# Sharing the expert weight sums between ScalarE, VectorE and GpSimd, and pre-adding the latent squares on VectorE

A Trainium2 kernel in raw Bass, reviewed for correctness before it was run.

## The reference

~~~python
import jax, jax.numpy as jnp
from jax import lax
import numpy as np
D_MODEL = 1024
BATCH = 1
SEQ = 128
DEPTH = 2
DEC_BATCH = 1
DEC_SEQ = 128
PAST_LEN = 128
GRID_W = 64
N_HEADS = 4
QK_NOPE = 128
QK_ROPE = 64
V_DIM = 128
Q_LORA = 384
KV_LORA = 256
POOL_W = 512
POOL_GROUPS = 4
POOL_WINDOWS = (2, 4, 8, 16)
POOL_CH = POOL_W // POOL_GROUPS
D_MIX = N_HEADS * V_DIM + POOL_W
D_IN = Q_LORA + KV_LORA + QK_ROPE + POOL_W
D_FF = 2816
N_EXPERTS = 8
TOP_K = 2
D_FF_EXPERT = 3584
N_DENSE = (DEPTH + 1) // 2
N_MOE = DEPTH // 2
ROPE_BASE = 10000.0
EPS = 1e-6
Q_BLOCK = 128
kernel_name = "hymba_mla_pool_prefix_dit_step"
def rmsnorm(x, g):
    xf = x.astype(jnp.float32)
    y = xf * lax.rsqrt(jnp.mean(xf * xf, axis=-1, keepdims=True) + EPS)
    return (y * g.astype(jnp.float32)).astype(x.dtype)
def ada_params(cond, w_ada, b_ada):
    m = jax.nn.silu(cond) @ w_ada + b_ada
    return jnp.split(m[..., None, :], 6, axis=-1)
def modulate(h, shift, scale):
    return h * (1.0 + scale) + shift
def rope_2d_tables(n_tok):
    t = jnp.arange(n_tok)
    rows = (t // GRID_W).astype(jnp.float32)
    cols = (t % GRID_W).astype(jnp.float32)
    half = QK_ROPE // 2
    freqs = ROPE_BASE ** (-jnp.arange(0, half, 2, dtype=jnp.float32) / half)
    ang_r = rows[:, None] * freqs
    ang_c = cols[:, None] * freqs
    ang = jnp.concatenate([ang_r, ang_r, ang_c, ang_c], axis=-1)
    return jnp.cos(ang), jnp.sin(ang)
def rotate_half_axial(x):
    xr = x.reshape(x.shape[:-1] + (2, 2, QK_ROPE // 4))
    return jnp.concatenate([-xr[..., 1:, :], xr[..., :1, :]], axis=-2).reshape(x.shape)
def apply_rope(x, cos, sin):
    xf = x.astype(jnp.float32)
    return (xf * cos + rotate_half_axial(xf) * sin).astype(x.dtype)
def mixer_inputs(h, w_in, q_norm_g, kv_norm_g, w_uq):
    b, s, _ = h.shape
    proj = h @ w_in
    cq, ckv_raw, kpe, u = jnp.split(proj, [Q_LORA, Q_LORA + KV_LORA, Q_LORA + KV_LORA + QK_ROPE], axis=-1)
    q = (rmsnorm(cq, q_norm_g) @ w_uq).reshape(b, s, N_HEADS, QK_NOPE + QK_ROPE)
    ckv = rmsnorm(ckv_raw, kv_norm_g)
    return q[..., :QK_NOPE], q[..., QK_NOPE:], ckv, kpe, u
def expand_kv(ckv, w_ukv):
    b, s, _ = ckv.shape
    kv = (ckv @ w_ukv).reshape(b, s, N_HEADS, QK_NOPE + V_DIM)
    return kv[..., :QK_NOPE], kv[..., QK_NOPE:]
def mla_attend(q_nope, q_pe, k_nope, k_pe, v):
    b, sq = q_nope.shape[:2]
    nb = sq // Q_BLOCK
    scale = (QK_NOPE + QK_ROPE) ** -0.5
    def block(qs):
        qn, qp = qs
        s = (jnp.einsum('bqhd,bkhd->bhqk', qn, k_nope, preferred_element_type=jnp.float32)
             + jnp.einsum('bqhr,bkr->bhqk', qp, k_pe, preferred_element_type=jnp.float32))
        p = jax.nn.softmax(s * scale, axis=-1).astype(v.dtype)
        return jnp.einsum('bhqk,bkhd->bqhd', p, v)
    def to_blocks(t):
        return t.reshape((b, nb, Q_BLOCK) + t.shape[2:]).swapaxes(0, 1)
    o = lax.map(block, (to_blocks(q_nope), to_blocks(q_pe)))
    return o.swapaxes(0, 1).reshape(b, sq, N_HEADS * V_DIM)
def multiscale_pool(u):
    b, s, _ = u.shape
    ug = u.reshape(b, s, POOL_GROUPS, POOL_CH).astype(jnp.float32)
    cs = jnp.concatenate([jnp.zeros((b, 1, POOL_GROUPS, POOL_CH), jnp.float32), jnp.cumsum(ug, axis=1)], axis=1)
    t = jnp.arange(s)
    outs = []
    for g, w in enumerate(POOL_WINDOWS):
        lo = jnp.maximum(t - w // 2, 0)
        hi = jnp.minimum(t + w // 2, s)
        cnt = (hi - lo).astype(jnp.float32)[None, :, None]
        outs.append((cs[:, hi, g] - cs[:, lo, g]) / cnt - ug[:, :, g])
    return jnp.stack(outs, axis=2).astype(u.dtype)
def mixer_output(attn, u, w_pool, pool_scale, w_out):
    b, s = attn.shape[:2]
    pooled = jnp.einsum('bsgc,gcd->bsgd', multiscale_pool(u), w_pool).reshape(b, s, POOL_W) * pool_scale
    return jnp.concatenate([attn, pooled], axis=-1) @ w_out
def swiglu(h, w_gate, w_up, w_down):
    return (jax.nn.silu(h @ w_gate) * (h @ w_up)) @ w_down
def moe_swiglu(h, w_router, we_gate, we_up, we_down):
    b, s, d = h.shape
    x = h.reshape(b * s, d)
    logits = (x @ w_router).astype(jnp.float32)
    top_v, top_i = lax.top_k(logits, TOP_K)
    top_w = jax.nn.softmax(top_v, axis=-1)
    gates = jnp.sum(jax.nn.one_hot(top_i, N_EXPERTS, dtype=jnp.float32) * top_w[..., None], axis=1).astype(h.dtype)
    y = jnp.zeros_like(x)
    for e in range(N_EXPERTS):
        y = y + gates[:, e:e + 1] * swiglu(x, we_gate[e], we_up[e], we_down[e])
    return y.reshape(b, s, d)
def channel_mixer(l, h, ffn_w_gate, ffn_w_up, ffn_w_down, moe_w_router, moe_w_gate, moe_w_up, moe_w_down):
    j = l // 2
    if l % 2 == 0:
        return swiglu(h, ffn_w_gate[j], ffn_w_up[j], ffn_w_down[j])
    return moe_swiglu(h, moe_w_router[j], moe_w_gate[j], moe_w_up[j], moe_w_down[j])
def setup_inputs(seed: int = 0) -> dict:
    key = jax.random.key(seed)
    ks = iter(jax.random.split(key, 32))
    f32 = jnp.float32
    def nrm(shape, fan_in, mult=1.0):
        return jax.random.normal(next(ks), shape, f32) * (mult * fan_in ** -0.5)
    def gain(shape):
        return 1.0 + 0.02 * jax.random.normal(next(ks), shape, f32)
    return {
        "x_prompt": jax.random.normal(next(ks), (BATCH, SEQ, D_MODEL), f32),
        "x_sample": jax.random.normal(next(ks), (DEC_BATCH, DEC_SEQ, D_MODEL), f32),
        "c": jax.random.normal(next(ks), (DEC_BATCH, D_MODEL), f32),
        "cache_ckv": jax.random.normal(next(ks), (DEC_BATCH, DEPTH, PAST_LEN, KV_LORA), f32),
        "cache_kpe": jax.random.normal(next(ks), (DEC_BATCH, DEPTH, PAST_LEN, QK_ROPE), f32),
        "c_ctx": jax.random.normal(next(ks), (D_MODEL,), f32),
        "norm1_g": gain((DEPTH, D_MODEL)),
        "norm2_g": gain((DEPTH, D_MODEL)),
        "w_ada": nrm((DEPTH, D_MODEL, 6 * D_MODEL), D_MODEL, 0.5),
        "b_ada": 0.02 * jax.random.normal(next(ks), (DEPTH, 6 * D_MODEL), f32),
        "w_in": nrm((DEPTH, D_MODEL, D_IN), D_MODEL),
        "q_norm_g": gain((DEPTH, Q_LORA)),
        "kv_norm_g": gain((DEPTH, KV_LORA)),
        "w_uq": nrm((DEPTH, Q_LORA, N_HEADS * (QK_NOPE + QK_ROPE)), Q_LORA),
        "w_ukv": nrm((DEPTH, KV_LORA, N_HEADS * (QK_NOPE + V_DIM)), KV_LORA),
        "w_pool": nrm((DEPTH, POOL_GROUPS, POOL_CH, POOL_CH), POOL_CH),
        "pool_scale": gain((DEPTH, POOL_W)),
        "w_out": nrm((DEPTH, D_MIX, D_MODEL), D_MIX),
        "ffn_w_gate": nrm((N_DENSE, D_MODEL, D_FF), D_MODEL),
        "ffn_w_up": nrm((N_DENSE, D_MODEL, D_FF), D_MODEL),
        "ffn_w_down": nrm((N_DENSE, D_FF, D_MODEL), D_FF),
        "moe_w_router": nrm((N_MOE, D_MODEL, N_EXPERTS), D_MODEL),
        "moe_w_gate": nrm((N_MOE, N_EXPERTS, D_MODEL, D_FF_EXPERT), D_MODEL),
        "moe_w_up": nrm((N_MOE, N_EXPERTS, D_MODEL, D_FF_EXPERT), D_MODEL),
        "moe_w_down": nrm((N_MOE, N_EXPERTS, D_FF_EXPERT, D_MODEL), D_FF_EXPERT),
        "final_norm_g": gain((D_MODEL,)),
    }
def reference(x_prompt, x_sample, c, cache_ckv, cache_kpe, c_ctx,
              norm1_g, norm2_g, w_ada, b_ada, w_in, q_norm_g, kv_norm_g, w_uq, w_ukv,
              w_pool, pool_scale, w_out, ffn_w_gate, ffn_w_up, ffn_w_down,
              moe_w_router, moe_w_gate, moe_w_up, moe_w_down, final_norm_g):
    n_lat = x_sample.shape[1]
    cos, sin = rope_2d_tables(n_lat)
    xc, xl = x_prompt, x_sample
    new_ckv, new_kpe = [], []
    for l in range(DEPTH):
        sh1, sc1, g1, sh2, sc2, g2 = ada_params(c_ctx, w_ada[l], b_ada[l])
        h = modulate(rmsnorm(xc, norm1_g[l]), sh1, sc1)
        q_nope, q_pe, ckv, kpe, u = mixer_inputs(h, w_in[l], q_norm_g[l], kv_norm_g[l], w_uq[l])
        k_nope, v = expand_kv(ckv, w_ukv[l])
        attn = mla_attend(q_nope, q_pe, k_nope, kpe, v)
        xc = xc + g1 * mixer_output(attn, u, w_pool[l], pool_scale[l], w_out[l])
        h = modulate(rmsnorm(xc, norm2_g[l]), sh2, sc2)
        xc = xc + g2 * channel_mixer(l, h, ffn_w_gate, ffn_w_up, ffn_w_down,
                                     moe_w_router, moe_w_gate, moe_w_up, moe_w_down)
        new_ckv.append(ckv)
        new_kpe.append(kpe)
        sh1, sc1, g1, sh2, sc2, g2 = ada_params(c, w_ada[l], b_ada[l])
        h = modulate(rmsnorm(xl, norm1_g[l]), sh1, sc1)
        q_nope, q_pe, ckv_lat, kpe_lat, u = mixer_inputs(h, w_in[l], q_norm_g[l], kv_norm_g[l], w_uq[l])
        q_pe = apply_rope(q_pe, cos[:, None, :], sin[:, None, :])
        kpe_lat = apply_rope(kpe_lat, cos, sin)
        ckv_all = jnp.concatenate([ckv_lat, cache_ckv[:, l].astype(ckv_lat.dtype)], axis=1)
        kpe_all = jnp.concatenate([kpe_lat, cache_kpe[:, l].astype(kpe_lat.dtype)], axis=1)
        k_nope, v = expand_kv(ckv_all, w_ukv[l])
        attn = mla_attend(q_nope, q_pe, k_nope, kpe_all, v)
        xl = xl + g1 * mixer_output(attn, u, w_pool[l], pool_scale[l], w_out[l])
        h = modulate(rmsnorm(xl, norm2_g[l]), sh2, sc2)
        xl = xl + g2 * channel_mixer(l, h, ffn_w_gate, ffn_w_up, ffn_w_down,
                                     moe_w_router, moe_w_gate, moe_w_up, moe_w_down)
    y_prompt = rmsnorm(xc, final_norm_g)
    y_sample = rmsnorm(xl, final_norm_g)
    new_ckv_arr = jnp.stack(new_ckv, axis=1)
    new_kpe_arr = jnp.stack(new_kpe, axis=1)
    return (y_prompt, y_sample, new_ckv_arr, new_kpe_arr)
_drawn_inputs = setup_inputs
def setup_inputs(seed=0):
    import zlib
    import numpy as np
    out = dict(_drawn_inputs(seed))
    spreads = {}
    factors = {'cache_kpe': 3.466,
     'norm1_g': 2.874,
     'norm2_g': 3.145,
     'q_norm_g': 7.433,
     'kv_norm_g': 2.89,
     'pool_scale': 5.742,
     'final_norm_g': 2.796}
    for name, (base, spread) in spreads.items():
        noise = np.random.default_rng([zlib.crc32(name.encode()), seed]).standard_normal(out[name].shape)
        drawn = base * np.exp(spread * noise) if base else spread * noise
        out[name] = __import__('jax').numpy.asarray(drawn.astype(out[name].dtype))
    for name, factor in factors.items():
        out[name] = (out[name] * factor).astype(out[name].dtype)
    return out
~~~

## The kernel before

This version passed the check below.

Parts that the change does not touch are left out, as marked.

~~~python
import itertools
import numpy as np
import concourse.bass as bass
from concourse import mybir
from contextlib import ExitStack
D = 1024
T = 128
DEPTH = 2
PAST = 128
GRID_W = 64
NH = 4
NOPE = 128
ROPE = 64
VD = 128
QL = 384
KL = 256
POOL_WINDOWS = (2, 4, 8, 16)
NG = len(POOL_WINDOWS)
POOL_W = 512
FF = 2816
NE = 8
FE = 3584
EPS = 1e-6
ROPE_BASE = 10000.0
KD = D // 128
KQ = QL // 128
KK = KL // 128
N2 = 2 * T
ADA = 6 * D
ADA_CHUNK = 512
ADA_COLS = 4 * ADA_CHUNK
ADA_GROUPS = ADA // ADA_COLS
ADA_ITEMS = KD * ADA_GROUPS
FC = 256
FSTEPS = FF // FC
SLOTS = 7
SLOT = 2048
PIECE = 1024
PIECES = 7
CAP = 96
ROUNDS = -(-N2 // CAP)
E_WIDTH = (512, 384)
E_COL = (0, 2048)
NSTEP = len(E_WIDTH)
SG = CAP // 32
assert sum(4 * w for w in E_WIDTH) == FE
GATE_BANKS, UP_BANKS = (0, 1, 2), (3, 4, 5)
DOWN = ((0, 0, 0, 6, 0), (0, 1, 0, 6, 1), (0, 2, 0, 6, 2), (0, 2, 1, 6, 3),
        (1, 0, 0, 6, 0), (1, 1, 0, 6, 1), (1, 2, 0, 6, 2), (1, 2, 1, 6, 3),
        (0, 0, 1, 7, 0), (0, 1, 1, 7, 1), (1, 0, 1, 7, 2), (1, 1, 1, 7, 3))
G_ORDER = ((0, 1, 2), (2, 0, 1))
DOWN_PLACE = {"m1": (5, 2), "m2": (6, 0), "m3": (7, 0), "m4": (6, 1), "m5": (7, 1), "m6": (7, 3), "m7": (5, 3),
              "h0a": (5, 0), "h0b": (6, 3), "h0c": (6, 2), "h1a": (5, 1), "h1b": (7, 2)}
DOWN_TURNS = (("m2", "m5", "m1", "m6", "m3", "m4", "h0c", "m7", "h0a", "h1a", "h1b"),
              ("h0b", "m2", "m5", "m1", "m6", "m3", "m4", "h1b", "m7", "h0a", "h1a"),
              ("m1", "h0b", "m2", "m5", "h1b", "m6", "m3", "m4", "h1b", "m7", "h0a"),
              ("m5", "m1", "m6", "m2", "m4", "h0c", "m7", "m3", "h1a", "h1b", "h0b"))
BLOCKS = sum(E_WIDTH) // 64
DOWN_ORDER = [(n, x, name) for n in range(BLOCKS) for x, name in enumerate(DOWN_TURNS[n % 4])]
DOWN_BEGINS = {next((n, x) for n, x, b in DOWN_ORDER if b == a) for a in DOWN_PLACE}
DOWN_ENDS = {max((n, x) for n, x, b in DOWN_ORDER if b == a) for a in DOWN_PLACE}
W_SUMS = 3
W_PLACES = 4
H_BLOCKS = 8
ROWS_BANK_FIRST = 5
GATHER_BANK = 0
FIRST_BANK = 6
TOGETHER = 4
GROUPS = {0: (1, 2, 3), 3: (4, 5, 6, 7)}
def gathers_before(e, rnd):
    if rnd:
        return 1 + 2 * len(GROUPS) + NE * (rnd - 1) + e + 1
    return 1 + 2 * sum(e >= group[0] for group in GROUPS.values())
COMBINE = ((0, 0, 6), (1, 0, 7), (0, 1, 6), (1, 1, 7))
COMBINE_END = ((0, 0, 0), (1, 0, 1), (0, 1, 2), (1, 1, 3))
PLACES_BANKS = (6, 7)
ROWS_KEPT = CAP * (NE - 1)
def combines_before(k):
    return k - (NE - 1)
X_BANK = {(0, 0): 4, (1, 0): 7, (0, 1): 1, (1, 1): 2}
GATE_BANK = {(0, 0): 3, (0, 1): 5, (1, 0): 6, (1, 1): 0}
SUMS = (0, 3, 5, 5, 7)
PAD = 8
TP = T + 2 * PAD
C_ID, C_ROT, C_COS, C_SIN, C_TRI, C_IOTA, C_CNT = (128 * i for i in range(7))
C_COLS = C_CNT + NG * 128
V_BADA, V_N1, V_N2 = 0, 96, 112
V_FIN, V_PS, V_QG, V_KG, V_CC, V_C = (128 + i for i in (0, 8, 16, 22, 26, 34))
V_B_ROWS = 42
def constants():
# ... lines 91 to 105 left out
    out[:, C_COS:C_COS + 128] = np.tile(np.cos(ang), (2, 1))
    out[:, C_SIN:C_SIN + 128] = np.tile(np.sin(ang), (2, 1))
# ... lines 108 to 113 left out
DIRECT = ("cache", "uq", "ukv", "pool", "ada")
IN_COLS = ((0, 256), (256, 512), (512, QL + KL + ROPE), (704, 960), (960, 1216))
HALF_COLS = ((0, 512), (512, QL + KL + ROPE), (704, 1216))
HK = KD // 2
HALF_PIECE = (0, 0, 1, 1, 2, 3, 4, 4, 5, 5)
HALF_OFFSET = (0, 128, 0, 128, 0, 0, 0, 128, 0, 128)
HALF_PIECES = 6
IN_LAST, IN_LATENTS = (5, 4), (4, 2)
FIRST_ITEMS = KD // 2
ADA_PLACES = {
# ... lines 124 to 126 left out
ADA_BEGIN = dict(zip(ADA_PLACES, itertools.accumulate(ADA_PLACES.values(), initial=0)))
assert sum(ADA_PLACES.values()) == DEPTH * ADA_ITEMS
ROWS_BANK = 6
TURNED_BANK = (7, 7, 7, 7, 7, 5)
SCORES_BANK = (4, 5, 2, 3)
POOL_BANK = (0, 1)
HEADS_BANK = (5, 4)
OUT_BANK = (7, 1, 0, 3)
TURNED_P = (0, 4, 2, 3)
SPLIT_AHEAD = (2, 4)
# ... lines 137 to 160 left out
STREAM = stream()
ITEM = {x: n for n, x in enumerate(STREAM)}
# ... lines 163 to 172 left out
TRANSFERS = {"cache": 3}
_count = [0] * SLOTS
ARRIVED = []
# ... lines 176 to 178 left out
DIRECT_USED = {("cache", 0): 1, ("uq", 0): 2, ("uq", 1): 2, ("pool", 0): 3, ("ukv", 0): 4}
# ... lines 180 to 182 left out
EXPERT = expert_items()
E_ITEM = {x: i for i, x in enumerate(EXPERT)}
E_ITEMS = len(EXPERT)
ESLOTS = 14
RING = ESLOTS * SLOT
E_SIZE = [SLOT if what == "d" else 4 * E_WIDTH[s] for what, s, _ in EXPERT]
E_BEGIN = [sum(E_SIZE[:i]) for i in range(E_ITEMS)]
E_TURNS = sum(E_SIZE) // RING
assert sum(E_SIZE) == E_TURNS * RING
assert all(a // RING == (a + n - 1) // RING for a, n in zip(E_BEGIN, E_SIZE))
E_PLACE = [a % RING for a in E_BEGIN]
E_FIRST = sum(a < RING for a in E_BEGIN)
assert E_BEGIN[:E_FIRST] == [SLOT * i for i in range(E_FIRST)]
E_SECOND = [i for i in range(1, E_ITEMS) if E_PLACE[i - 1] // SLOT == E_PLACE[i] // SLOT]
def arrival(i):
    return ESLOTS + E_SECOND.index(i) if i in E_SECOND else E_PLACE[i] // SLOT
E_SEM = [arrival(i) for i in range(E_ITEMS)]
SEMS = max(E_SEM) + 1
# ... lines 201 to 204 left out
E_ARRIVED = [16 * sum(E_SEM[x] == E_SEM[i] for x in range(i + 1)) for i in range(E_ITEMS)]
E_PER_SEM = [16 * E_SEM.count(x) for x in range(SEMS)]
MOE_ARRIVED = _count + [0] * (SEMS - SLOTS)
def program(nc, ins, consts, y_prompt, y_sample, new_ckv, new_kpe, y_rows):
# ... lines 209 to 212 left out
    ALU = mybir.AluOpType
    ACT = mybir.ActivationFunctionType
    AX = mybir.AxisListType
    SCALE = float(NOPE + ROPE) ** -0.5
    ctx = ExitStack()
    with ctx:
# ... lines 219 to 223 left out
        def sem(name):
            return ctx.enter_context(nc.semaphore(name))
# ... lines 226 to 301 left out
        P = P1[:, :, :, :].bitcast(f32)
        token_rows_at = place_at[0]
        PT = sb("PT", 128, NE, 2, 128, dt=f32r)
# ... lines 305 to 332 left out
        h_s4 = (hm[:, :, 384:384 + 16 * n0].rearrange("p a (j t) -> p a j t", t=32), sg[:, :, 384:384 + 32 * n1 // SG].rearrange("p a (j t) -> p a j t", t=32))
        def quarters(n):
            w = ering[:, E_PLACE[E_ITEM["d", 0, 0] + n]:E_PLACE[E_ITEM["d", 0, 0] + n] + SLOT].rearrange("p (r n) -> p r n", r=2)
            return w[:, 0, 0:512], w[:, 0, 512:1024], w[:, 1, 0:512], w[:, 1, 512:1024]
        def arrived_quarters(eng, k, n):
            i = E_ITEM["d", 0, 0] + n
            eng.wait_ge(in_slot[E_SEM[i]], k * E_PER_SEM[E_SEM[i]] + (MOE_ARRIVED[E_SEM[i]] + E_ARRIVED[i]))
# ... lines 340 to 342 left out
        ps = ctx.enter_context(nc.psum_tensor("ps", [128, 8, 512], f32))
# ... lines 344 to 348 left out
        vecT_done, vecT_ready, ident_in = sem("vecT_done"), sem("vecT_ready"), sem("ident_in")
        xT_done, x_ready = sem("xT_done"), sem("x_ready")
        silu_ready, ada_used = sem("silu_ready"), sem("ada_used")
        mrow_ready, modT_done, mod_ready, amod_ready = (sem(x) for x in ("mrow_ready", "modT_done", "mod_ready", "amod_ready"))
        sums_ready, pool_sums_ready = sem("sums_ready"), sem("pool_sums_ready")
        sq_ready, ss_done, rt_ready, rs_ready, rs_done = (sem(x) for x in ("sq_ready", "ss_done", "rt_ready", "rs_ready", "rs_done"))
        rqk_ready, rqk_done = sem("rqk_ready"), sem("rqk_done")
        normed, h_ready, h_last_ready = sem("normed"), sem("h_ready"), sem("h_last_ready")
        hxh_ready, hx_ready = sem("hxh_ready"), sem("hx_ready")
        rows_first_ready, mod_first_turned, mod_first_ready, amod_first_ready = (sem(x) for x in ("rows_first_ready", "mod_first_turned", "mod_first_ready", "amod_first_ready"))
        hxh_first_ready, hx_begun = sem("hxh_first_ready"), sem("hx_begun")
        cacheT_ready, kv_done = sem("cacheT_ready"), sem("kv_done")
        u_ready, sqqk_ready, ssqk_done, kpe_rot_done = (sem(x) for x in ("u_ready", "sqqk_ready", "ssqk_done", "kpe_rot_done"))
        rtqk_ready, qkvn_ready, kpe_ready = (sem(x) for x in ("rtqk_ready", "qkvn_ready", "kpe_ready"))
        qraw_ready, qpe_rot_done, qpe_ready = (sem(x) for x in ("qraw_ready", "qpe_rot_done", "qpe_ready"))
        k_ready, v_ready, s_done, nmx_ready, p_ready, pn_ready = (sem(x) for x in ("k_ready", "v_ready", "s_done", "nmx_ready", "p_ready", "pn_ready"))
        pT_done, pT_low_ready, pT_high_ready, o_done, oh_ready, ol_ready = (sem(x) for x in ("pT_done", "pT_low_ready", "pT_high_ready", "o_done", "oh_ready", "ol_ready"))
        pool_ready, pooledh_ready, pooledl_ready = (sem(x) for x in ("pool_ready", "pooledh_ready", "pooledl_ready"))
        kv_outT_done, kv_out_ready, stored = (sem(x) for x in ("kv_outT_done", "kv_out_ready", "stored"))
        fsg_ready, fh_ready, fxh_ready, fx_ready, ffn_done = (sem(x) for x in ("fsg_ready", "fh_ready", "fxh_ready", "fx_ready", "ffn_done"))
        h2T_done, h2_ready, logits_done, sel_ready, rank_done = (sem(x) for x in ("h2T_done", "h2_ready", "logits_done", "sel_ready", "rank_done"))
        e1_ready, top2_ready = sem("e1_ready"), sem("top2_ready")
        h2h_ready, h2l_ready = sem("h2h_ready"), sem("h2l_ready")
        P_ready, PT_done, PT_first_ready, PT_last_ready = (sem(x) for x in ("P_ready", "PT_done", "PT_first_ready", "PT_last_ready"))
        now_ready = sem("now_ready")
        xt_done, xt_first_ready, xt_last_ready = sem("xt_done"), sem("xt_first_ready"), sem("xt_last_ready")
        gate_done, gate_first_ready, gate_last_ready = sem("gate_done"), sem("gate_first_ready"), sem("gate_last_ready")
        over_ready, shift_ready = sem("over_ready"), sem("shift_ready")
        eg_done, eu_done, esg_ready, eh_ready, eT_ready = (sem(x) for x in ("eg_done", "eu_done", "esg_ready", "eh_ready", "eT_ready"))
        Y_even_ready, Y_ready, Yh_ready, Yl_ready = sem("Y_even_ready"), sem("Y_ready"), sem("Yh_ready"), sem("Yl_ready")
        cmb_done, gated_ready = sem("cmb_done"), sem("gated_ready")
        Y_first_end, Y_last_end, Y_added_end = (sem(x) for x in ("Y_first_end", "Y_last_end", "Y_added_end"))
        Y_row_even, Y_row_ready, Y_row_stored = sem("Y_row_even"), sem("Y_row_ready"), sem("Y_row_stored")
        h_sums_ready = sem("h_sums_ready")
        wsum_ready, wsum_used, wdif_ready = (sem(x) for x in ("wsum_ready", "wsum_used", "wdif_ready"))
        rows_in = [sem(f"rows_in{b}") for b in range(2)]
        rows_weighed, rows_added = sem("rows_weighed"), sem("rows_added")
        cmb_end = sem("cmb_end")
        yss_ready, yrt_ready, yrs_ready, y_ready = sem("yss_ready"), sem("yrt_ready"), sem("yrs_ready"), sem("y_ready")
        gat_half = sem("gat_half")
        gat_done, xg_first_ready, xg_last_ready = sem("gat_done"), sem("xg_first_ready"), sem("xg_last_ready")
        dve_step, act_step, pool_step = sem("dve_step"), sem("act_step"), sem("pool_step")
        ident = cst[:, C_ID:C_ID + 128]
        class Steps:
            def __init__(self, eng, semaphore):
                self.eng, self.sem, self.n = eng, semaphore, 0
            def __call__(self, instruction):
# ... lines 396 to 438 left out
        def _(sp):
# ... lines 440 to 449 left out
            for n, (kind, l, j) in enumerate(STREAM):
# ... lines 451 to 466 left out
                elif kind == "ukv":
                    sp.dma_start(slot(n, KK, NH * (NOPE + VD)), w["ukv"][l]).then_inc(s, 16)
                elif kind == "ada" and l == 0 and j < KD:
                    half, k = divmod(j, FIRST_ITEMS)
# ... lines 471 to 498 left out
            def together(i):
                n = 3 if i + 2 == E_ITEM["d", 0, 0] else 2 if EXPERT[i][0] == "g" else 1
                return list(range(i, i + n))
            def load_all(e, begin, end, used):
                i = begin
                while i < end:
                    items = together(i)
                    sp.wait_ge(pieces_used, used + (MP0 + max(before_in_place(x) for x in items)))
                    for x in items:
                        load(e, x)
# ... lines 509 to 519 left out
            for i in range(E_FIRST):
# ... lines 521 to 525 left out
                else:
                    sp.wait_ge(pieces_used, MP0)
                load(0, i)
            experts(0)
# ... lines 530 to 542 left out
        def _(pool):
            step = Steps(pool, pool_step)
            nc.gpsimd.memset(silu_c[:, :, :], 0.0).then_inc(cleared, 1)
            nc.gpsimd.memset(eps[:, :], EPS)
            nc.gpsimd.memset(ones[:, :], 1.0).then_inc(cleared, 1)
            pool.wait_ge(xT_done, 1)
            nc.gpsimd.memset(up, 0.0).then_inc(cleared, 1)
# ... lines 550 to 552 left out
            for l in range(DEPTH):
                pool.wait_ge(u_ready, l + 1)
                src = up
                for g, w in enumerate(POOL_WINDOWS):
# ... lines 557 to 567 left out
                    if g == NG - 1:
                        last.then_inc(pool_ready, 1)
                    else:
                        step(last)
                    src = dst
                if l == 0:
                    for r in (1, 2):
                        pool.wait_ge(sq_ready, 4 * 2 + r + 1)
                        if r > 1:
                            pool.wait_ge(pool_sums_ready, r - 1)
                        nc.gpsimd.tensor_tensor(sq[:, 0:2, :], sq[:, 0:2, :], sq[:, 2 * r:2 * r + 2, :], ALU.add).then_inc(pool_sums_ready, 1)
            pool.wait_ge(h2_ready, 4)
            for k in range(NE - 1):
                pool.wait_ge(Y_row_ready, 1 + 2 * k)
                for n in range(BLOCKS):
                    t = BLOCKS * k + n
                    arrived_quarters(pool, k, n)
                    if n >= 2:
                        pool.wait_ge(pieces_used, k * E_ITEMS + (MP0 + E_ITEM["d", 0, 0] + n - 1))
                    b11, b12, b21, b22 = quarters(n)
                    nc.gpsimd.tensor_tensor(wdif[:, t % 2, :], b22, b12, ALU.subtract).then_inc(wdif_ready, 1)
            pool.wait_ge(Y_row_stored, 16 * NE)
            for j in range(2):
                for b in range(2):
                    if j:
# ... lines 593 to 596 left out
        def _(act):
            step = Steps(act, act_step)
            A = nc.scalar.activation
# ... lines 600 to 605 left out
            split = [0]
            def upto(q_end):
                for q in range(split[0], min(q_end, MP0)):
                    n = next(n for n in range(N0) if PIECE0[n + 1] > q)
# ... lines 610 to 612 left out
                    if q >= PIECES:
                        act.wait_ge(pieces_used, q - PIECES + 1)
                    raw = raw_piece(n, half)
                    A(next(halves(q, raw)), raw, ACT.Copy).then_inc(high_ready, 1)
                    split[0] = q + 1
            AHEAD = PIECES - 1
# ... lines 619 to 744 left out
            for c in range(FSTEPS):
                upto(min(end("gate", 0, c) + AHEAD, within("gate", 0, c)))
                act.wait_ge(pieces_used, end("gate", 0, c))
                if c >= 2:
                    act.wait_ge(fh_ready, c - 1)
# ... lines 750 to 754 left out
                if c >= 2:
                    act.wait_ge(pieces_used, end("down", 0, c - 2))
                A(fx[:, c % 2, :, 0, :], fh[:, c % 2, :].rearrange("p (k t) -> p k t", t=N2), ACT.Copy).then_inc(fxh_ready, 1)
            mixer(1)
# ... lines 759 to 769 left out
            act.wait_ge(e1_ready, 1)
            A(stat[:, 28:29], stat[:, 24:25], ACT.Silu).then_inc(esg_ready, 1)
            act.dma_start(fin, ins["final_norm_g"].rearrange("(o n) -> o n", o=1).to_broadcast([128, D])).then_inc(small_in, 16)
            def take_xg(n, bank=GATHER_BANK):
# ... lines 774 to 781 left out
                    for m in range(4):
                        last = A(xg[:, 4 * turn + m, group[0] % TOGETHER:group[-1] % TOGETHER + 1, :],
                                 ps[:, GATHER_BANK + m, 0:len(group) * CAP].rearrange("p (e t) -> p e t", t=CAP), ACT.Copy)
                        if m % 2:
                            last.then_inc((xg_first_ready, xg_last_ready)[m // 2], 1)
            def take_Y_row(k):
                A(Yt[:, :], ps[:, ROWS_BANK_FIRST, :], ACT.Copy).then_inc(Y_row_even, 1)
                act.wait_ge(Y_row_even, 2 * k - 1)
                A(Y_a[0:32, :], Yt[64:96, :], ACT.Copy)
                A(Y_b[64:96, :], Yt[32:64, :], ACT.Copy).then_inc(Y_row_even, 1)
                act.wait_ge(Y_row_ready, 1 + 2 * k)
                act.dma_start(y_rows[CAP * (k - 1):CAP * k, :], Y_row[0:CAP, :]).then_inc(Y_row_stored, 16)
            def take_Y(n):
                A(Yh[0:CAP, 0:512], ps[0:CAP, 6, :], ACT.Copy).then_inc(Yh_ready, 1)
                A(Yt[0:64, :], ps[0:64, 7, :], ACT.Copy).then_inc(Y_even_ready, 1)
                A(Yh[64:CAP, 512:1024], ps[96:128, 6, :], ACT.Copy).then_inc(Yh_ready, 1)
                act.wait_ge(Y_ready, n)
                A(Yh[0:64, 512:1024], Yt[0:64, :], ACT.Copy).then_inc(Yh_ready, 1)
            def experts(rnd):
                if rnd:
                    act.wait_ge(pieces_used, NE * rnd * E_ITEMS + MP0)
                    take_Y(combines_before(NE * rnd))
                take_xg(gathers_before(0, rnd), GATHER_BANK if rnd else FIRST_BANK)
                if rnd == 0:
                    act.wait_ge(h2_ready, 4)
# ... lines 807 to 809 left out
                    act.dma_start(y_rows[ROWS_KEPT:ROWS_KEPT + 1, :], Y_row[0:1, :]).then_inc(Y_row_stored, 16)
                def expert(e, begins=False, ends=False):
                    k = e + NE * rnd
                    if not begins:
                        act.wait_ge(pieces_used, k * E_ITEMS + MP0)
                        if rnd:
                            take_Y(combines_before(k))
                        else:
                            take_Y_row(k)
                    for turn in range(2) if begins and rnd else ():
                        act.wait_ge(PT_done, 2 * rnd + turn)
                        A(PT[0:CAP, 4 * turn:4 * turn + 2, :, :], ps[0:CAP, PLACES_BANKS[0], :].rearrange("p (e b t) -> p e b t", e=2, b=2), ACT.Copy).then_inc(PT_first_ready, 1)
                    for s, width in enumerate(E_WIDTH):
                        for j, g in enumerate(G_ORDER[s]):
                            act.wait_ge(eg_done, (k * NSTEP + s) * SG + (j + 1))
                            A(sg[:, g, 0:width], ps[:, GATE_BANKS[g], 0:width], ACT.Silu).then_inc(esg_ready, 1)
                    if rnd:
                        if not ends:
                            take_xg(gathers_before(e + 1, rnd))
                    elif e in GROUPS:
                        take_group(GROUPS[e])
                expert(0, begins=True)
                if rnd == 0:
                    for e in range(1, NE - 1):
                        expert(e)
                else:
                    with act.Fori(1, NE - 1) as e:
                        expert(e)
                expert(NE - 1, ends=True)
            experts(0)
            act.wait_ge(over_ready, 1)
            more = act.value_load(over[0:1, 0:1])
            with act.If(more > 0):
                for rnd in range(1, ROUNDS):
                    experts(rnd)
                act.wait_ge(pieces_used, NE * ROUNDS * E_ITEMS + MP0)
            A(stat[:, 30:31], eps[:, 0:1], ACT.Sqrt)
            act.wait_ge(pieces_used, NE * E_ITEMS + MP0)
            A(Yt[0:64, :], ps[0:64, 7, :], ACT.Copy).then_inc(Y_row_even, 1)
            A(Y_whole[64:CAP, 512:1024], ps[96:128, 6, :], ACT.Copy).then_inc(Y_last_end, 1)
# ... lines 850 to 863 left out
        def _(dve):
            step = Steps(dve, dve_step)
            V = nc.vector
            split = [0]
            AHEAD = PIECES - 1
            def upto(q_end):
                for q in range(split[0], min(q_end, MP0)):
                    n = next(n for n in range(N0) if PIECE0[n + 1] > q)
                    raw = raw_piece(n, q - PIECE0[n])
                    hi, lo = halves(q, raw)
                    dve.wait_ge(high_ready, q + 1)
                    V.tensor_tensor(lo, raw, hi, ALU.subtract).then_inc(low_ready, 1)
                    split[0] = q + 1
            dve.wait_ge(xT_done, 1)
# ... lines 878 to 906 left out
            def norm_b(t, halves_too=True):
# ... lines 908 to 913 left out
                if halves_too:
                    dve.wait_ge(h_ready, t + 1)
                    step(V.tensor_copy(hx[:, 0:4, 0, :], hT[:, 0:4, :]))
                    for q in range(2):
                        if q:
                            dve.wait_ge(hxh_ready, t + 1)
                        x = slice(4 * q, 4 * q + 4)
                        V.tensor_tensor(hx[:, x, 1, :], hT[:, x, :], hx[:, x, 0, :], ALU.subtract).then_inc(hx_ready, 1)
            def take_mod(m):
                l, j = divmod(m, ADA_GROUPS)
# ... lines 924 to 950 left out
            def norm_b_first(half):
# ... lines 952 to 962 left out
                step(V.tensor_copy(hx[:, x, 0, :], hT[:, x, :]))
                V.tensor_tensor(hx[:, x, 1, :], hT[:, x, :], hx[:, x, 0, :], ALU.subtract).then_inc(hx_begun, 1)
            def lows_of_last(half):
                x = slice(4 * half + 2, 4 * half + 4)
                dve.wait_ge((hxh_first_ready, hxh_ready)[half], 1)
                V.tensor_tensor(hx[:, x, 1, :], hT[:, x, :], hx[:, x, 0, :], ALU.subtract).then_inc(hx_ready, 1)
            def take_cache(l):
                dve.wait_ge(direct_used, 4 * l + DIRECT_USED["cache", 0])
                if l:
                    dve.wait_ge(pieces_used, end("down", 0, FSTEPS - 1))
                V.tensor_copy(ckvT[:, :, 2 * T:], ps[:, 3, 0:2 * PAST].rearrange("p (k t) -> p k t", k=KK))
                V.tensor_copy(kpeT[:, 2 * T:], ps[:, 3, 2 * PAST:3 * PAST]).then_inc(cacheT_ready, 1)
# ... lines 975 to 993 left out
                    last = V.scalar_tensor_tensor(x, src(k, b), mod[:, l, 24 * i + 16 + k, b:b + 1], x, ALU.mult, ALU.add)
                if k % 2:
                    last.then_inc(x_ready, 1)
                if k == KD - 1:
                    dve.wait_ge(x_ready, 4 * (2 * l + i + 2))
            def mixer(l):
                if l:
                    upto(min(first("in", l, 0) + AHEAD, within("down", 0, FSTEPS - 1)))
                    take_amod(l, 0)
                    norm_a(2 * l)
                    norm_b(2 * l)
                    take_cache(l)
                upto(min(end("in", l, IN_LAST[l]) + AHEAD, within("in", l, IN_LAST[l])))
                dve.wait_ge(pieces_used, end("in", l, IN_LAST[l]))
                dve.wait_ge(cleared, 3)
                if l:
                    dve.wait_ge(pool_ready, l)
                for i in range(2):
                    last = V.tensor_copy(up[:, 2 * i:2 * i + 2, :, PAD:PAD + T], ps[:, 4 + i, :].rearrange("p (g b t) -> p g b t", g=2, b=2))
                last.then_inc(u_ready, 1)
                dve.wait_ge(rtqk_ready, l + 1)
                V.reciprocal(rtqk[:, :], rtqk[:, :]).then_inc(rqk_ready, 1)
                dve.wait_ge(consts_in, 16)
                dve.wait_ge(kpe_rot_done, l + 1)
                V.tensor_copy(kpeT[:, 0:T], kpe_raw[:, 0:T])
                V.tensor_tensor(kpeT[:, T:2 * T], kpe_raw[:, T:2 * T], cst[:, C_COS:C_COS + T], ALU.mult)
# ... lines 1020 to 1068 left out
                for i in range(2):
                    dve.wait_ge(oh_ready, 2 * l + i + 1)
                    V.tensor_tensor(hx[:, 2 * i:2 * i + 2, 1, :], ps[:, HEADS_BANK[i], :].rearrange("p (h t) -> p h t", h=2), hx[:, 2 * i:2 * i + 2, 0, :], ALU.subtract).then_inc(ol_ready, 1)
                for j in range(4):
                    upto(min(end("out", l, j) + AHEAD, within("out", l, j)))
                    if j > 1:
                        add_squares(2 * l + 1, (j - 1,))
                    dve.wait_ge(pieces_used, end("out", l, j))
                    for m in (2 * j, 2 * j + 1):
                        residual(l, 0, m, lambda k, b: ps[:, OUT_BANK[k // 2], (k % 2) * N2 + b * T:(k % 2) * N2 + (b + 1) * T])
# ... lines 1079 to 1082 left out
            for c in range(FSTEPS):
                if c == 0:
                    upto(end("up", 0, c))
                upto(min(end("up", 0, c) + AHEAD, within("up", 0, c)))
                dve.wait_ge(pieces_used, end("up", 0, c))
                dve.wait_ge(fsg_ready, c + 1)
                V.tensor_tensor(fh[:, c % 2, :], fsg[:, c % 2, :], ps[:, 1, :], ALU.mult).then_inc(fh_ready, 1)
                dve.wait_ge(fxh_ready, c + 1)
                dve.wait_ge(fh_ready, c + 1)
                V.tensor_tensor(fx[:, c % 2, :, 1, :], fh[:, c % 2, :].rearrange("p (k t) -> p k t", t=N2), fx[:, c % 2, :, 0, :], ALU.subtract).then_inc(fx_ready, 1)
                if c == 1:
                    take_mod(3)
# ... lines 1095 to 1097 left out
            for k in range(KD):
                if k % 2 == 0 and k < KD - 2:
                    dve.wait_ge(ffn_done, k // 2 + 1)
                elif k == KD - 2:
                    dve.wait_ge(pieces_used, end("down", 0, FSTEPS - 1))
                residual(0, 1, k, lambda k, b: ps[:, 2 + k // 2, (k % 2) * N2 + b * T:(k % 2) * N2 + (b + 1) * T])
            mixer(1)
# ... lines 1105 to 1175 left out
            def take_Y_row(k):
                dve.wait_ge(pieces_used, k * E_ITEMS + MP0)
                dve.wait_ge(Y_row_even, 2 * k - 1)
                u2 = Y_b[96:128, :]
# ... lines 1180 to 1187 left out
                V.tensor_tensor(Y_row[0:CAP, 512:1024], ps[0:CAP, 7, :], Y_b[0:CAP, :], ALU.add).then_inc(Y_row_ready, 1)
            def sum_weights(k, n, j):
                at = W_SUMS * (BLOCKS * k + n) + j
                b11, b12, b21, b22 = quarters(n)
                before = wsum[:, (at - 1) % W_PLACES, :]
                if j == 0:
                    arrived_quarters(dve, k, n)
                else:
                    dve.wait_ge(wsum_ready, at)
                if at >= W_PLACES:
                    dve.wait_ge(wsum_used, at - W_PLACES + 1)
                x, y = ((b12, b11), (b22, before), (b21, before))[j]
                V.tensor_tensor(wsum[:, at % W_PLACES, :], x, y, ALU.subtract).then_inc(wsum_ready, 1)
            def sum_hidden(s, j):
                a11, a12, a21, a22 = (hidden(s, g, odd) for g in range(2) for odd in range(2))
                if j == 0:
                    V.tensor_tensor(h_s3[s], a11, a21, ALU.subtract)
                elif j == 1:
                    step(V.tensor_tensor(a21, a21, a22, ALU.add))
                elif j == 2:
                    step(V.tensor_tensor(h_s2[s], a21, a11, ALU.subtract))
                else:
                    split = dict(a=(2, SG)[s])
                    parts = (x.rearrange("p (a j) t -> p a j t", **split) for x in (a12, h_s2[s]))
                    V.tensor_tensor(h_s4[s], *parts, ALU.subtract).then_inc(h_sums_ready, 1)
            def add_rows():
                for j in range(2):
# ... lines 1215 to 1223 left out
            def add_Y(e, n, copied=True):
# ... lines 1225 to 1227 left out
                dve.wait_ge(Yh_ready, 3 * n - 2)
                V.tensor_tensor(Yl[0:CAP, 0:512], ps[0:CAP, 6, :], Yh[0:CAP, 0:512], ALU.subtract).then_inc(Yl_ready, 1)
                dve.wait_ge(Y_even_ready, n)
                V.tensor_tensor(Yt[0:64, :], ps[64:128, 7, :], Yt[0:64, :], ALU.add).then_inc(Y_ready, 1)
# ... lines 1232 to 1234 left out
                dve.wait_ge(Yh_ready, 3 * n)
                V.tensor_tensor(Yl[0:64, 512:1024], Yt[0:64, :], Yh[0:64, 512:1024], ALU.subtract).then_inc(Yl_ready, 1)
            def weigh(e, n, r, combined=cmb_done, weighted=gated_ready, places=COMBINE):
                b, half, bank = places[r]
# ... lines 1239 to 1253 left out
            def experts(rnd):
# ... lines 1255 to 1261 left out
                if rnd == 0:
                    for b in range(2):
                        dve.wait_ge(h2h_ready, b + 1)
                        V.tensor_tensor(h2l[:, b, :], h2[:, b, :], h2h[:, b, :], ALU.subtract).then_inc(h2l_ready, 1)
                    find_rows()
                    weigh_tokens()
                    dve.wait_ge(stored, 32 * DEPTH)
                def expert(e, begins=False, ends=False):
                    k = e + NE * rnd
                    if begins and not rnd:
# ... lines 1272 to 1284 left out
                    for s, width in enumerate(E_WIDTH):
                        for j, g in enumerate(G_ORDER[s]):
                            n = (k * NSTEP + s) * SG
                            dve.wait_ge(esg_ready, n + (j + 2))
                            if j < SG - 1:
                                dve.wait_ge(eu_done, (k * NSTEP + s) * (SG - 1) + (j + 1))
                            else:
                                dve.wait_ge(pieces_used, k * E_ITEMS + (MP0 + E_ITEM["u", s, KD - 1] + 1))
                            turn = SG * s + j
                            if turn >= 2 or not begins or rnd:
                                dve.wait_ge(eT_ready, k * NSTEP * SG + (turn - 1))
                            V.tensor_tensor(hm[:, turn % 2, 0:width], sg[:, g, 0:width], ps[:, UP_BANKS[g], 0:width], ALU.mult).then_inc(eh_ready, 1)
                            dve.wait_ge(eh_ready, n + (j + 1))
                            V.transpose(eT[s][:, g, :, :].rearrange("p (n o) t -> p n o t", o=2),
# ... lines 1299 to 1362 left out
        def _(pe):
# ... lines 1364 to 1453 left out
            def project(out, q, order, waits=None):
                hi, lo = piece(q, KD)
                for n, k in enumerate(order):
# ... lines 1457 to 1461 left out
                    last = mm(out, lo[:, k, :], xh, start=False, stop=n == KD - 1)
                last.then_inc(pieces_used, 1)
            def project_out(l, m, pooled):
                hi, lo = piece(first("out", l, m // 2) + m % 2, KD)
# ... lines 1466 to 1473 left out
                if not pooled:
                    last.then_inc(pieces_used, 1)
            def half_bank(bank, half):
                return ps[:, bank, half * N2:(half + 1) * N2]
            def project_half(half, i, bank, side):
# ... lines 1479 to 1494 left out
                if i == 9 or HALF_PIECE[i + 1] != HALF_PIECE[i]:
                    last.then_inc(pieces_used, 1)
            def direct(out, ws, x):
                for k, w in enumerate(ws):
                    last = mm(out, w, x[:, k, :], start=k == 0, stop=k == len(ws) - 1)
                return last
            def mixer(l):
# ... lines 1502 to 1521 left out
                                pe.wait_ge(cacheT_ready, 1)
                            project_half(half, i, bank, side)
                            if half == 0:
                                if 2 <= i < 2 + FIRST_ITEMS:
                                    first_mod_rows(range(FIRST_ITEMS + i - 2, FIRST_ITEMS + i - 1))
                                if i == 6:
                                    turn_first(1)
                else:
                    for i, (bank, side) in enumerate(blocks):
                        if i == 3:
                            pe.wait_ge(cacheT_ready, l + 1)
                        project(half_bank(bank, side), first("in", l, 0) + i, range(KD), (4 * l + 1) if i == 0 else None)
                pe.wait_ge(sqqk_ready, l + 1)
                for m in range(KQ + KK):
                    for b in range(2):
                        a = 2 * (m >= KQ) + b
                        last = mm(ps[:, 1, a:a + 1], sqqk[:, m, b * T:(b + 1) * T], ones[:, 0:1], start=m == 0 and b == 0, stop=m in (KQ - 1, KQ + KK - 1), skip_group_check=True)
                last.then_inc(ssqk_done, 1)
                pe.wait_ge(consts_in, 16)
                rot = cst[:, C_ROT:C_ROT + 128]
                mm(ps[:, 2, 0:T], rot, kpe_raw[:, T:], start=True, stop=True).then_inc(kpe_rot_done, 1)
                beside = items_at("latents", l)
                mod_rows(beside[:len(beside) - 4])
                pe.wait_ge(rqk_ready, l + 1)
                for a in range(4):
                    last = mm(ps[:, 3, a * 128:(a + 1) * 128], rtqk[:, a:a + 1].to_broadcast([128, 128]), ident, start=True, stop=True)
                last.then_inc(rqk_done, 1)
                mod_rows(beside[-4:-2])
                pe.wait_ge(qkvn_ready, l + 1)
                pe.wait_ge(u_ready, l + 1)
                w0 = slot(arrived("uq", l, 0), 2, NH * (NOPE + ROPE))
                w1 = slot(arrived("uq", l, 1), 1, NH * (NOPE + ROPE))
# ... lines 1554 to 1918 left out
OVER_LIMIT = float(CAP)
_INS = ["x_prompt", "x_sample", "c", "cache_ckv", "cache_kpe", "c_ctx", "norm1_g", "norm2_g", "w_ada", "b_ada", "w_in",
        "q_norm_g", "kv_norm_g", "w_uq", "w_ukv", "w_pool", "pool_scale", "w_out", "ffn_w_gate", "ffn_w_up", "ffn_w_down",
        "moe_w_router", "moe_w_gate", "moe_w_up", "moe_w_down", "final_norm_g"]
_OUTS = [(1, T, D), (1, T, D), (1, DEPTH, T, KL), (1, DEPTH, T, ROPE)]
def kernel(**inputs):
# ... lines 1925 to 1929 left out
    for name in _INS:
        a = np.ascontiguousarray(inputs[name])
        arrays[f"in_{name}"] = a
        aps[name] = nc.dram_tensor(f"in_{name}", a.shape, f32, kind="ExternalInput").ap()
    arrays["in_constants"] = constants()
    consts = nc.dram_tensor("in_constants", (128, C_COLS), f32, kind="ExternalInput").ap()
    outs = [nc.dram_tensor(f"out_{i}", s, f32, kind="ExternalOutput").ap() for i, s in enumerate(_OUTS)]
    y_rows = nc.dram_tensor("y_rows", (ROWS_KEPT + 1, D), f32, kind="Internal").ap()
# ... lines 1938 to 1941 left out
~~~

## The change

For experts 1, 2, 4, 5 and 6 of the first round, ScalarE copies one operand of each weight sum after the expert's first four into a free PSUM bank. VectorE then takes only one input from SBUF and does not contend with GpSimd's weight differences. For experts 0 and 3, whose banks 0 to 3 hold the gathers, VectorE computes the differences itself and GpSimd skips them. Separately, VectorE adds the squares of the query and key latents across chunks, so that TensorE needs four one-column matmuls instead of ten.

~~~diff
--- before.py
+++ after.py
@@ -60,14 +60,17 @@
 DOWN_BEGINS = {next((n, x) for n, x, b in DOWN_ORDER if b == a) for a in DOWN_PLACE}
 DOWN_ENDS = {max((n, x) for n, x, b in DOWN_ORDER if b == a) for a in DOWN_PLACE}
 W_SUMS = 3
 W_PLACES = 4
-H_BLOCKS = 8
+COPY_BANKS = (0, 1, 3, 2)
+COPY_FIRST = W_PLACES
+COPIES = W_SUMS * BLOCKS - COPY_FIRST
 ROWS_BANK_FIRST = 5
 GATHER_BANK = 0
 FIRST_BANK = 6
 TOGETHER = 4
 GROUPS = {0: (1, 2, 3), 3: (4, 5, 6, 7)}
+COPIED = [e for e in range(NE - 1) if e not in GROUPS]
 def gathers_before(e, rnd):
     if rnd:
         return 1 + 2 * len(GROUPS) + NE * (rnd - 1) + e + 1
     return 1 + 2 * sum(e >= group[0] for group in GROUPS.values())
@@ -357,9 +360,9 @@
         hxh_ready, hx_ready = sem("hxh_ready"), sem("hx_ready")
         rows_first_ready, mod_first_turned, mod_first_ready, amod_first_ready = (sem(x) for x in ("rows_first_ready", "mod_first_turned", "mod_first_ready", "amod_first_ready"))
         hxh_first_ready, hx_begun = sem("hxh_first_ready"), sem("hx_begun")
         cacheT_ready, kv_done = sem("cacheT_ready"), sem("kv_done")
-        u_ready, sqqk_ready, ssqk_done, kpe_rot_done = (sem(x) for x in ("u_ready", "sqqk_ready", "ssqk_done", "kpe_rot_done"))
+        u_ready, sqqk_ready, sqqk_added, ssqk_done, kpe_rot_done = (sem(x) for x in ("u_ready", "sqqk_ready", "sqqk_added", "ssqk_done", "kpe_rot_done"))
         rtqk_ready, qkvn_ready, kpe_ready = (sem(x) for x in ("rtqk_ready", "qkvn_ready", "kpe_ready"))
         qraw_ready, qpe_rot_done, qpe_ready = (sem(x) for x in ("qraw_ready", "qpe_rot_done", "qpe_ready"))
         k_ready, v_ready, s_done, nmx_ready, p_ready, pn_ready = (sem(x) for x in ("k_ready", "v_ready", "s_done", "nmx_ready", "p_ready", "pn_ready"))
         pT_done, pT_low_ready, pT_high_ready, o_done, oh_ready, ol_ready = (sem(x) for x in ("pT_done", "pT_low_ready", "pT_high_ready", "o_done", "oh_ready", "ol_ready"))
@@ -379,9 +382,9 @@
         cmb_done, gated_ready = sem("cmb_done"), sem("gated_ready")
         Y_first_end, Y_last_end, Y_added_end = (sem(x) for x in ("Y_first_end", "Y_last_end", "Y_added_end"))
         Y_row_even, Y_row_ready, Y_row_stored = sem("Y_row_even"), sem("Y_row_ready"), sem("Y_row_stored")
         h_sums_ready = sem("h_sums_ready")
-        wsum_ready, wsum_used, wdif_ready = (sem(x) for x in ("wsum_ready", "wsum_used", "wdif_ready"))
+        wsum_ready, wsum_used, wdif_ready, wcopy_ready = (sem(x) for x in ("wsum_ready", "wsum_used", "wdif_ready", "wcopy_ready"))
         rows_in = [sem(f"rows_in{b}") for b in range(2)]
         rows_weighed, rows_added = sem("rows_weighed"), sem("rows_added")
         cmb_end = sem("cmb_end")
         yss_ready, yrt_ready, yrs_ready, y_ready = sem("yss_ready"), sem("yrt_ready"), sem("yrs_ready"), sem("y_ready")
@@ -576,9 +579,9 @@
                         if r > 1:
                             pool.wait_ge(pool_sums_ready, r - 1)
                         nc.gpsimd.tensor_tensor(sq[:, 0:2, :], sq[:, 0:2, :], sq[:, 2 * r:2 * r + 2, :], ALU.add).then_inc(pool_sums_ready, 1)
             pool.wait_ge(h2_ready, 4)
-            for k in range(NE - 1):
+            for k in COPIED:
                 pool.wait_ge(Y_row_ready, 1 + 2 * k)
                 for n in range(BLOCKS):
                     t = BLOCKS * k + n
                     arrived_quarters(pool, k, n)
@@ -790,8 +793,21 @@
                 A(Y_a[0:32, :], Yt[64:96, :], ACT.Copy)
                 A(Y_b[64:96, :], Yt[32:64, :], ACT.Copy).then_inc(Y_row_even, 1)
                 act.wait_ge(Y_row_ready, 1 + 2 * k)
                 act.dma_start(y_rows[CAP * (k - 1):CAP * k, :], Y_row[0:CAP, :]).then_inc(Y_row_stored, 16)
+            def copy_quarters(k):
+                act.wait_ge(esg_ready, k * NSTEP * SG + NSTEP * SG + 1)
+                for at in range(COPY_FIRST, W_SUMS * BLOCKS):
+                    n, j = divmod(at, W_SUMS)
+                    if j == 0 or at == COPY_FIRST:
+                        arrived_quarters(act, k, n)
+                    if at >= COPY_FIRST + len(COPY_BANKS):
+                        act.wait_ge(wsum_ready, W_SUMS * BLOCKS * k + at - len(COPY_BANKS) + 1)
+                    bank = COPY_BANKS[at % len(COPY_BANKS)]
+                    if bank == UP_BANKS[0]:
+                        act.wait_ge(eh_ready, k * NSTEP * SG + SG + 2)
+                    b11, b12, b21, b22 = quarters(n)
+                    A(ps[:, bank, :], (b12, b22, b21)[j], ACT.Copy).then_inc(wcopy_ready, 1)
             def take_Y(n):
                 A(Yh[0:CAP, 0:512], ps[0:CAP, 6, :], ACT.Copy).then_inc(Yh_ready, 1)
                 A(Yt[0:64, :], ps[0:64, 7, :], ACT.Copy).then_inc(Y_even_ready, 1)
                 A(Yh[64:CAP, 512:1024], ps[96:128, 6, :], ACT.Copy).then_inc(Yh_ready, 1)
@@ -827,8 +843,10 @@
                         if not ends:
                             take_xg(gathers_before(e + 1, rnd))
                     elif e in GROUPS:
                         take_group(GROUPS[e])
+                    elif not ends:
+                        copy_quarters(k)
                 expert(0, begins=True)
                 if rnd == 0:
                     for e in range(1, NE - 1):
                         expert(e)
@@ -1002,8 +1020,13 @@
                     take_amod(l, 0)
                     norm_a(2 * l)
                     norm_b(2 * l)
                     take_cache(l)
+                upto(end("in", l, IN_LAST[l]))
+                dve.wait_ge(sqqk_ready, l + 1)
+                V.tensor_tensor(sqqk[:, 2:4, :], sqqk[:, 2:4, :], sqqk[:, 1:5:3, :], ALU.add).then_inc(sqqk_added, 1)
+                dve.wait_ge(sqqk_added, 2 * l + 1)
+                V.tensor_tensor(sqqk[:, 2, :], sqqk[:, 2, :], sqqk[:, 0, :], ALU.add).then_inc(sqqk_added, 1)
                 upto(min(end("in", l, IN_LAST[l]) + AHEAD, within("in", l, IN_LAST[l])))
                 dve.wait_ge(pieces_used, end("in", l, IN_LAST[l]))
                 dve.wait_ge(cleared, 3)
                 if l:
@@ -1196,9 +1219,17 @@
                     dve.wait_ge(wsum_ready, at)
                 if at >= W_PLACES:
                     dve.wait_ge(wsum_used, at - W_PLACES + 1)
                 x, y = ((b12, b11), (b22, before), (b21, before))[j]
+                own = at - W_SUMS * BLOCKS * k
+                if k in COPIED and own >= COPY_FIRST:
+                    dve.wait_ge(wcopy_ready, COPIES * COPIED.index(k) + own - COPY_FIRST + 1)
+                    x = ps[:, COPY_BANKS[own % len(COPY_BANKS)], :]
                 V.tensor_tensor(wsum[:, at % W_PLACES, :], x, y, ALU.subtract).then_inc(wsum_ready, 1)
+                if j == 0 and k not in COPIED:
+                    if n >= 2:
+                        dve.wait_ge(pieces_used, k * E_ITEMS + (MP0 + E_ITEM["d", 0, 0] + n - 1))
+                    V.tensor_tensor(wdif[:, (BLOCKS * k + n) % 2, :], b22, b12, ALU.subtract).then_inc(wdif_ready, 1)
             def sum_hidden(s, j):
                 a11, a12, a21, a22 = (hidden(s, g, odd) for g in range(2) for odd in range(2))
                 if j == 0:
                     V.tensor_tensor(h_s3[s], a11, a21, ALU.subtract)
@@ -1530,13 +1561,13 @@
                     for i, (bank, side) in enumerate(blocks):
                         if i == 3:
                             pe.wait_ge(cacheT_ready, l + 1)
                         project(half_bank(bank, side), first("in", l, 0) + i, range(KD), (4 * l + 1) if i == 0 else None)
-                pe.wait_ge(sqqk_ready, l + 1)
-                for m in range(KQ + KK):
+                pe.wait_ge(sqqk_added, 2 * l + 2)
+                for i in range(2):
                     for b in range(2):
-                        a = 2 * (m >= KQ) + b
-                        last = mm(ps[:, 1, a:a + 1], sqqk[:, m, b * T:(b + 1) * T], ones[:, 0:1], start=m == 0 and b == 0, stop=m in (KQ - 1, KQ + KK - 1), skip_group_check=True)
+                        a = 2 * i + b
+                        last = mm(ps[:, 1, a:a + 1], sqqk[:, KQ - 1 + i, b * T:(b + 1) * T], ones[:, 0:1], start=a == 0, stop=True, skip_group_check=True)
                 last.then_inc(ssqk_done, 1)
                 pe.wait_ge(consts_in, 16)
                 rot = cst[:, C_ROT:C_ROT + 128]
                 mm(ps[:, 2, 0:T], rot, kpe_raw[:, T:], start=True, stop=True).then_inc(kpe_rot_done, 1)
~~~

## The check

The check is the build for the chip, then a run in the instruction-level simulator with its race detector on. The run must end, and the outputs must be finite and agree with the reference within bounds. The ways it can end:

A. it passes
B. a data race: two accesses to the same memory (SBUF, PSUM or DRAM) that nothing orders, a PSUM bank conflict among them
C. a semaphore race: a wait that different increments can meet, or an increment or clear that is not ordered with a wait and can change what the wait sees
D. deadlock or hang: instructions wait on each other for ever, whether the build finds the cycle, the simulator stops, or the run times out
E. NaN or inf turns up in an output or on the way
F. wrong values: finite, but they differ from the reference by more than the check allows
G. a read of memory that was never written or still holds another tile's data, or an access out of bounds
H. the build refuses the kernel: no space, an operand or instruction that the hardware rules do not allow, or a check of the builder such as low-precision accumulation
I. the chip stops the program with an error

## The review, before the run

**PSUM banks 0 to 3 (`COPY_BANKS`): highest risk.**
- Banks 0, 1 and 2 are gate banks. ScalarE waits for `esg_ready` at 6k+7. The early Silu on `stat` adds 1 and each expert adds 6, so this value is exactly the end of expert k's last Silu.
- Bank 3 is `UP_BANKS[0]`. `G_ORDER[1] = (2, 0, 1)` puts g=0 at j=1, so VectorE's read of it raises `eh_ready` to 6k+5. That equals `k * NSTEP * SG + SG + 2`.
- `DOWN_PLACE` uses only banks 5 to 7, so the down matmuls stay away.
- The group gathers use banks 0 to 3, but only in experts 0 and 3, which `COPIED` leaves out.
- The next gate matmuls follow the down matmuls. Those need all 42 sums, and each copied bank was read before its sum was signalled.
- The Trainium skill's PSUM page says ScalarE writes do not change the written bits. The next gate group must therefore start fresh, as it already had to.

**Copy counts.**
- `BLOCKS` is 14, so there are 42 sums and `COPIES` is 38. ScalarE covers own indices 4 to 41.
- VectorE waits for 38·index + own − 3, which is the count after that copy. Both sides choose the bank by own % 4.
- Operands agree: `(b12, b22, b21)[j]` on ScalarE matches x in `sum_weights`.
- Bank reuse waits for `wsum_ready` at 42k + at − 3, the count after sum at−4. The first reuse is at=8, and the code tests `at >= 8`.

**Weight ring.** ScalarE waits for arrival at own 4 (block 1) and at every later j=0. The chain copy, `wcopy_ready`, VectorE sum, `wsum_ready`, PE, `pieces_used`, SP reload keeps the slot until the copy has read it.

**`wdif` and `wdif_ready`, now with two producers.**
- VectorE makes k=0 and 3; GpSimd makes 1, 2, 4, 5 and 6. The cumulative count stays 14k+n+1.
- GpSimd enters k=1 or 4 only after `Y_row_ready`, which VectorE raises after `pieces_used` reports the previous expert finished.
- VectorE enters k=3 after the same `pieces_used` wait in `take_Y_row`. Increments of different engines therefore cannot mix.
- Within an expert, slot reuse waits for block n−2, as before. The skipped experts cost GpSimd nothing, because its waits are absolute.

**Deadlock.**
- VectorE's difference n waits for PE to finish block n−2, whose sums and difference were issued earlier. The older `wsum_used` wait already reached into that block.
- ScalarE has no other duty during the down phase of a copied expert.
- Copy 6 needs `eh_ready` at 6k+5, so VectorE must issue that product before sum 6. That call order is in lines not shown. `COPY_FIRST = W_PLACES` fits four early sums and the rest after the products.

**Latent squares.**
- `1:5:3` picks chunks 1 and 4. Chunk 2 becomes 1+2, chunk 3 becomes 3+4, and then chunk 2 gains chunk 0. TensorE reads chunks 2 and 3, the q and k totals.
- `sqqk_added` goes 1, 2 in layer 0 and 3, 4 in layer 1. The waits 2l+1 and 2l+2 match, and the dependent second add has its own wait.
- `start=a==0` clears bank 1 once. The other three columns find clear bits and overwrite, as in the earlier code.
- VectorE first runs `upto(end("in", l, IN_LAST[l]))`, so every low half that PE needs for the projections exists before VectorE blocks on `sqqk_ready`. PE already needed all those pieces before the sums matmul, so no cycle is added.

**Operands and numerics.** The sum takes one PSUM and one SBUF input, within the PSUM page's limit of one PSUM tensor input. The copies are fp32 into full banks. Reordering the fp32 additions of squares is harmless.

**Build.** The change takes two more semaphores. `H_BLOCKS` is deleted and no shown line uses it; a hidden use would stop the build. The strided slice must count two elements.

**Least trusted place.** The order of `sum_weights` calls against the last products in VectorE's hidden expert body, with the removed constant second.

Chances: A 83%, B 4%, C 2%, D 4%, E 0.5%, F 2%, G 1%, H 3%, I 0.5%.

Forecast: A

## The result

The version passed the check. It also gave the right result on a Trainium2 chip.

## An earlier try

An earlier version of this change failed with a data race:

~~~text
RaceCondition: Single-core race (core 0)
WRITE(ps) without proper synchronization with prior op READ(ps) which is Activation instruction #309, but this WRITE is only synchronized with Activation instructions through #307.
Prior Instruction I-2286 : ACT Activation wait:S[eg_done]>=11 out=[dt.float32@sg_92_set:[[1536, 128], [1, 384]]] in=[dt.float32@ps_set:[[4096, 128], [1, 384]], 0, 1, 0] func=ActivationFunctionType.Silu  update:S[esg_ready]++1
Current Instruction I-2290 : ACT Activation wait:S[in_slot1]>=384 out=[dt.float32@ps_set:[[4096, 128], [1, 512]]] in=[dt.float32@ering_52_set+3584:[[28672, 128], [1, 512]], 0, 1, 0] func=ActivationFunctionType.Copy  update:S[wcopy_ready]++1
~~~

From that version to this one:

~~~diff
--- before.py
+++ after.py
@@ -789,18 +789,19 @@
                             last.then_inc((xg_first_ready, xg_last_ready)[m // 2], 1)
             def take_Y_row(k):
                 A(Yt[:, :], ps[:, ROWS_BANK_FIRST, :], ACT.Copy).then_inc(Y_row_even, 1)
                 act.wait_ge(Y_row_even, 2 * k - 1)
                 A(Y_a[0:32, :], Yt[64:96, :], ACT.Copy)
                 A(Y_b[64:96, :], Yt[32:64, :], ACT.Copy).then_inc(Y_row_even, 1)
                 act.wait_ge(Y_row_ready, 1 + 2 * k)
                 act.dma_start(y_rows[CAP * (k - 1):CAP * k, :], Y_row[0:CAP, :]).then_inc(Y_row_stored, 16)
             def copy_quarters(k):
+                act.wait_ge(esg_ready, k * NSTEP * SG + NSTEP * SG + 1)
                 for at in range(COPY_FIRST, W_SUMS * BLOCKS):
                     n, j = divmod(at, W_SUMS)
                     if j == 0 or at == COPY_FIRST:
                         arrived_quarters(act, k, n)
                     if at >= COPY_FIRST + len(COPY_BANKS):
                         act.wait_ge(wsum_ready, W_SUMS * BLOCKS * k + at - len(COPY_BANKS) + 1)
                     bank = COPY_BANKS[at % len(COPY_BANKS)]
                     if bank == UP_BANKS[0]:
                         act.wait_ge(eh_ready, k * NSTEP * SG + SG + 2)
~~~

## Which parts matter

Each of these was run through the same check:

- the change without its part at lines 831 to 1006 (from `expert(0, begins=True)`) of the kernel before: deadlocked ("DeadlockException: Deadlock detected! / simulate(): machine quiescent with 39 timeline(s) still parked — deadlock: /   core 0 I-1418: parked on SemWait { wait: SyncWait { sync_type: semaphore, id: 142, ant_name: Some("sq_ready"), wait_mode: sem_ge_imm, wait_value: Some(10), wait_reg: None }, receive_overhead_ns: 35 }")
- the change without its part at lines 1200 to 1538 (from `V.tensor_tensor(wsum[:, at % W_PLACES, :], x, y, ALU.subtract).then_in`) of the kernel before: failed with a data race ("RaceCondition: Single-core race (core 0) / READ(arena_75) without proper synchronization with prior op WRITE(arena_75) which is DVE instruction #46, but this READ is only synchronized with DVE instructions through #45. / Prior Instruction I-3201 : DVE TensorTensor wait:S[sqqk_ready]>=1 out=[dt.float32@arena_75_set+2688:[[9216, 128], [1, 512]]] in=[dt.float32@arena_75_set+2688:[[9216, 128], [1, 512]], dt.float32@arena_75_set+2432:[[9216, 128], [768, 2], [1, 256]]] op=AluOpType.add  update:S[sqqk_added]++1")

## Why

**Copies into banks 0 to 3.** The earlier try decides this place. Its prior instruction waits for `eg_done` at 11. In the wait `(k * NSTEP + s) * SG + (j + 1)` that value means k=1, s=1, j=1, so g=0 and bank 0.

The current instruction reads `ering` at 3584, which is 2048 + 1536: quarter b22 of block 1. With `divmod(4, 3)` this is own index 4, the first copy of expert 1. `COPY_BANKS[0]` sends it to bank 0.

ScalarE therefore wrote a bank that its own earlier Silu might still be reading. Code order on one engine was not accepted as an ordering.

The only difference to this version is `act.wait_ge(esg_ready, k * NSTEP * SG + NSTEP * SG + 1)`. The small Silu on `stat` adds 1 and each expert adds 6. For k=1 the wait is 13, reached only when expert 1's last Silu has completed.

A wait one lower would leave out the last Silu, g=1, whose bank 1 the copy at own index 5 overwrites. That slip was not run.

**Bank 3 and reuse.** Bank 3 is an up bank. Its last reader in an expert before the copies is VectorE's product with s=1, j=1, which brings `eh_ready` to 6k+5. ScalarE waits for `k * NSTEP * SG + SG + 2`, the same value.

On reuse, own index 8 of expert 1 waits for `wsum_ready` at 42 + 8 − 3 = 47. That is the 42 sums of expert 0 and own sums 0 to 4, so bank 0 has been read. VectorE's `wcopy_ready` wait gives 1 for the first copy and 39 for the first copy of expert 2, since `COPIES` is 38. These waits follow from counting; no run that tests one of them alone is shown.

**Squares of the latents.** The tool line for the first add shows its output at 2688 over 512 elements. Its second input is at 2432 with `[768, 2], [1, 256]`. Chunks are 256 wide, so this is chunks 2 and 3 plus chunks 1 and 4, and the slice `1:5:3` does hold two chunks.

The second add waits for `sqqk_added` at 2l+1. PE waits for 2l+2.

One left-out part covers the place of VectorE's two adds and also the call of `copy_quarters`. That run deadlocked. In layer 0 PE stands at `pe.wait_ge(sqqk_added, 2 * l + 2)`, and the adds that should raise it are gone. The printed wait, `sq_ready` at 10, matches GpSimd's `4 * 2 + r + 1` with r=1. It looks like a later consequence.

The other left-out part spans VectorE's `wcopy_ready` wait with its PSUM operand, the `wdif` lines and the PE lines. It failed with a race on a write by the first add. The reader is not printed. PE reading `sqqk` after only its old `sqqk_ready` wait fits.

**`wdif` with two producers.** VectorE makes experts 0 and 3, GpSimd the other five, so the count stays 14k+n+1. GpSimd starts expert k after `Y_row_ready` at 1+2k. For k ≥ 1, `take_Y_row` raises that after `dve.wait_ge(pieces_used, k * E_ITEMS + MP0)`. VectorE passes the same kind of wait before expert 3.

**Not settled.** Both left-out runs are explained by the squares, ahead of the experts, so neither tests the split of `wdif` or the `wcopy_ready` wait. PE's down and gate order, and where `sum_weights` is called, are in lines left out; there only the pass speaks.

## On a chip

The version also gave the right result on a Trainium2 chip, but that does not show every timing to be safe: by the Trainium skill's PSUM page, two engines on one bank and quadrant at once raise an error and can corrupt data. Here the `eh_ready`, `wcopy_ready` and `wsum_ready` waits keep ScalarE's writes and VectorE's reads of a bank apart, which rests on the code. Whether the earlier try's unordered write would have gone wrong on the chip is not shown.

## The review in hindsight

The forecast of A was right. The deciding step was counting `esg_ready` to 6k+7 and finding it "exactly the end of expert k's last Silu". The earlier try shows that the same code without that wait races.

The check of `eh_ready` at 6k+5 and the 2l+1, 2l+2 counts for `sqqk_added` were also worked out with numbers.

One gap is real but did not matter. The review did not say why ScalarE has to wait for its own Silus at all, though code order on one engine was exactly what the race detector refused. Its open point that the strided slice "must count two elements" was already answered by its own reading that `1:5:3` picks chunks 1 and 4, which the printed operand confirms.

## What to carry to other kernels

When an engine writes a PSUM bank that its own earlier instruction read, look for a wait on that instruction's completion; the race detector did not accept code order on ScalarE. Count the semaphore with every increment made before the loop, because one extra increment shifts the needed value by one. When an in-place add is put between a producer and a consumer, move the consumer's wait to the add's semaphore and supply every increment: the run that left out the adds deadlocked, and the race in the run that left out the consumer's side fits a consumer still on the old wait.
